# A change to a kernel

A Trainium2 kernel in raw Bass. Each change is traced through the code before it is run; then its result is given, and at the end why.

## The inputs

From the reference program:

~~~python
D_MODEL = 1024
BATCH = 1
SEQ = 256
DEPTH = 1
N_HEADS_ATTN = 8
HEAD_DIM = 64
D_ATTN = N_HEADS_ATTN * HEAD_DIM
Q_BLOCK = 128
D_SSM = D_MODEL // 2
SSM_GROUP = 16
N_SSM_GROUPS = D_SSM // SSM_GROUP
SSM_STATE = 64
DT_MIN = 1e-3
DT_MAX = 1e-1
N_EXPERT_GROUPS = 4
EXPERTS_PER_GROUP = 8
N_EXPERTS = N_EXPERT_GROUPS * EXPERTS_PER_GROUP
TOP_K = 2
D_EXPERT = D_MODEL // 4
D_IN_PROJ = 3 * D_ATTN + N_HEADS_ATTN + D_SSM + 2 * D_MODEL
EPS = 1e-6
NEG_INF = -1e30
DEPTH_2 = 2
N_MIXERS = 2
MEM_LEN = 256
MEM_HEADS = 4
MEM_WIDTH = MEM_HEADS * HEAD_DIM
MIX_WIDTH = D_MODEL - MEM_WIDTH
CONV_WIDTH = 31
MOBA_HEADS = MIX_WIDTH // HEAD_DIM
MOBA_BLOCK = 256
MOBA_TOPK = 3
Q_CHUNK = 64
N_GROUPS = 4
EXPERT_TOPK = 2
D_EXPERT_2 = 512
LN_EPS = 1e-5
DEEPNORM_ALPHA = (2 * DEPTH_2) ** 0.25
DEEPNORM_BETA = (8 * DEPTH_2) ** -0.25
N_CONV_LAYERS = (DEPTH_2 + 1) // 2
N_MOBA_LAYERS = DEPTH_2 // 2
_drawn_inputs = setup_inputs
def setup_inputs(seed=0):
    out = dict(first_inputs(seed))
    for name, value in second_inputs(seed + 1).items():
        if name != "x":
            out[name + "_2"] = value
    return out
def setup_inputs(seed=0):
    import zlib
    import numpy as np
    out = dict(_drawn_inputs(seed))
    spreads = {}
    factors = {'norm_mix_g': 3.116,
     'q_norm_g': 8.0,
     'k_norm_g': 5.363,
     'ssm_A_re': 64.0,
     'ssm_B_re': 3.074,
     'ssm_C_re': 2.871,
     'b_router_group': 12.714,
     'b_router_expert': 14.719,
     'conv_dw_b_2': 5.36,
     'conv_ln_g_2': 74.06,
     'conv_ln_b_2': 71.112,
     'b_rg_2': 7.703,
     'b_re_2': 21.683,
     'norm_ffn_g': 3.304}
    for name, (base, spread) in spreads.items():
        noise = np.random.default_rng([zlib.crc32(name.encode()), seed]).standard_normal(out[name].shape)
        drawn = base * np.exp(spread * noise) if base else spread * noise
        out[name] = __import__('jax').numpy.asarray(drawn.astype(out[name].dtype))
    for name, factor in factors.items():
        out[name] = (out[name] * factor).astype(out[name].dtype)
    return out
~~~

## The kernel

This version passes the check below. Parts that the changes do not touch are left out, as marked.

~~~python
from collections import namedtuple
from contextlib import ExitStack
import numpy as np
import concourse.bass as bass
from concourse import mybir
ALU = mybir.AluOpType
ACT = mybir.ActivationFunctionType
AX = mybir.AxisListType
F32 = mybir.dt.float32
I32 = mybir.dt.int32
P = 128
D = 1024
KD = D // P
# ... lines 14 to 16 left out
NE, NG, EPG = 32, 4, 8
NR = NG + NE
TOP_K = 2
GROUP = {"e1": 4, "e2": 2, "e3": 2}
CAPS = {e: P // x for e, x in GROUP.items()}
STEPS = {e: NE // x for e, x in GROUP.items()}
PASSES = {e: T // c - 1 for e, c in CAPS.items()}
ITEMS = {e: TOP_K * T // c for e, c in CAPS.items()}
NOVF = max(ITEMS.values())
# ... lines 26 to 38 left out
KEYS_AT, VALUES_AT = 2, 3
TAPS = 31
MIX = 768
# ... lines 42 to 68 left out
CHUNKS = [n for part in STREAM for n in part] + ["memkv"]
PLACES = ((0, 1, 2), (3, 4, 5, 0, 2, 1), (0, 1, 2, 3, 4, 5))
FIRST_LOADS = {"e1": (0, 1, 2, 3, 4, 5, 10, 11, 6, 7, 8, 9), "e2": (3, 4, 5, 0, 2, 1), "e3": (1, 2, 3, 4, 0, 5)}
def build(nc, ins, out):
    ctx = ExitStack()
    with ctx:
        _build(ctx, nc, ins, out)
def _build(ctx, nc, ins, out):
# ... lines 77 to 79 left out
    def flag(name):
        if name not in sems:
            sems[name] = ctx.enter_context(nc.semaphore(name))
        return sems[name]
# ... lines 84 to 87 left out
    x_sb = sb("x_sb", [P, TH, D])
# ... lines 89 to 95 left out
    before = sb("before", [P, P])
# ... lines 97 to 100 left out
    rows = sb("rows", [P, 2, D])
# ... lines 102 to 128 left out
    h_tok = at(0, TH, D)
# ... lines 130 to 176 left out
    xh = at(0, TH, D)
# ... lines 178 to 195 left out
    mem_tok = at(9216, TH, D)
# ... lines 197 to 223 left out
    square_junk = at(14336, D)
    qk_sq = at(13312, TH, 1024)
    tiles = {"e1": (S, Sw, SwT, xg, sg, hT, PT_buf[:, :, :, :].rearrange("p a b t -> p (a b t)"), at(8992, 256)),
             "e2": (nF[:, :].rearrange("p (a h c) -> p a h c", a=1, h=TH), at(11648, 2, TH, P), vec[:, 512:768], at(12160, 1, KD, P),
                    vec[:, 0:512], at(13184, 4, P), at(14208, D), at(13696, 512))}
    tiles["e3"] = tiles["e2"]
    rest = (tiles["e2"][6], at(13184, D))
    r_over = at(10656, NE, max(PASSES.values()))
# ... lines 232 to 234 left out
    def router_tiles(home):
        def part(off, *dims):
            a = home[:, off:off + int(np.prod(dims))]
            return a if len(dims) == 1 else a.rearrange("p (a b) -> p a b", b=dims[1])
        return RouterTiles(part(0, TH, NR), part(72, TH, NG), part(80, TH, NG),
                           *(part(88 + 8 * n, TH, NG) for n in range(4)),
                           *(part(120 + 2 * n, TH) for n in range(13)),
                           *(part(160 + 64 * n, TH, NE) for n in range(6)),
                           part(600, NE), part(640, 2 * NOVF + 2), part(680, NOVF),
                           *(part(700 + NE * n, NE) for n in range(3)),
                           *(part(800 + NOVF * NE * n, NOVF, NE) for n in range(2)),
                           *(part(1824 + NE // 2 * n, NE // 2) for n in range(2)),
                           part(544, TH, 8), part(560, TH))
    routed = {"e1": router_tiles(at(8192, 1856)), "e2": router_tiles(rows[:, :, :].rearrange("p r d -> p (r d)"))}
# ... lines 249 to 289 left out
    use2("F")
# ... lines 291 to 327 left out
    plan_moe("e2")
    before_moe["e2"] = list(uses)
    plan_turn("x3T", 4)
    for th in range(TH):
        use2("mv1", th)
    use2("qm3")
    for n in range(3):
        use2("mq", n)
    plan_attention("at3m", 4)
    for n in range(3):
        use2("mk", n)
    for th in range(TH):
        use(("mv0", th), th)
    plan_attention("at3", 12, 1)
    for n in range(4):
        use(("res3", n), (0, 1, 4, 5)[n])
    plan_moe("e3")
    before_moe["e3"] = list(uses)
    def open_bank(pe, *name):
        b, m = plan[name]
        if m:
            pe.wait_ge(bank_free[b], m)
        return b
    def close_bank(ins, *name):
        ins.then_inc(bank_full[plan[name][0]], 1)
    def full(eng, *name):
        b, m = plan[name]
        eng.wait_ge(bank_full[b], m + 1)
        return psum[:, b, :]
    def read_out(ins, *name):
        ins.then_inc(bank_free[plan[name][0]], 1)
    def evacuated(eng, *name):
        b, m = plan[name]
        eng.wait_ge(bank_free[b], m + 1)
    last_use = {"u": ("u", 1), "q": ("q", 1), "k": ("k", 1), "v": ("v", 1), "glu": ("glu", 1), "pa": ("pa", 3),
                "ps": ("ps", 3), "wo0": ("res1", 3), "wo1": ("res1", 3), "c3": ("qm2",),
                "w2o0": ("res2", 3), "w2o1": ("res2", 3), "m0": ("mq", 1), "m1": ("mk", 0), "m2": ("mk", 2),
                "m3": ("mv0", 1), "m4": ("qm3",), "w3o0": ("res3", 3), "w3o1": ("res3", 3)}
    for n in range(4):
        last_use[f"g{n}"] = ("gate", 2 * n + 1)
    for n in range(3):
        last_use[f"c{n}"] = ("conv", 2 * n + 1)
    EXTRA_SLOT = 2 * NSLOT
    ROWS_SLOT = EXTRA_SLOT + 4
    X_SLOT = ROWS_SLOT + 1
    ARENA_SLOTS = (X_SLOT + 1, X_SLOT + 2)
    UP_SLOT = ARENA_SLOTS[-1] + 1
    ALL_SLOTS = UP_SLOT + 1
    loaded = [flag(f"loaded{s}") for s in range(ALL_SLOTS)]
    used = [flag(f"used{s}") for s in range(ALL_SLOTS)]
    loads, moe_uses = [0] * ALL_SLOTS, [0] * ALL_SLOTS
    holder = [None] * NSLOT
    where, moe_loads, moe_used, moe_after = {}, {}, {}, {}
    for part, (names, width) in enumerate(zip(STREAM, (3, NSLOT, NSLOT))):
        for n, c in enumerate(names):
            s = PLACES[part][n % width]
            where[c] = (s, loads[2 * s], holder[s] or (moe_uses[2 * s], moe_uses[2 * s + 1]))
            loads[2 * s] += 1
            holder[s] = c
        e = f"e{part + 1}"
        moe_loads[e], moe_used[e], moe_after[e] = list(loads), list(moe_uses), list(holder)
        holder = [None] * NSLOT
        for s in range(ALL_SLOTS):
            if s >= ROWS_SLOT and s != UP_SLOT:
                n = 0 if part else 4
            elif part:
                n = 8 if s // 2 in (0, 1, EXTRA_SLOT // 2, EXTRA_SLOT // 2 + 1) or s in (2 * UP_AHEAD, UP_SLOT) else 16
            else:
                n = 4 if s in (6, 7, 8, 9) else 8 * (s < EXTRA_SLOT)
            loads[s] += n
            moe_uses[s] += n
    def load_chunk(sp, c):
        s, _, prior = where[c]
        if isinstance(prior, str):
            full(sp, *last_use[prior])
        else:
            for half in range(2):
                if prior[half]:
                    sp.wait_ge(used[2 * s + half], prior[half] + SEED)
        sp.dma_start(ring[:, s, :], ins["stream"][CHUNKS.index(c)]).then_inc(loaded[2 * s], 16)
    def chunk(pe, c, inner):
        s, before_, _ = where[c]
        pe.wait_ge(loaded[2 * s], 16 * (before_ + 1))
        return ring[:, s, :].rearrange("p (k n) -> p k n", n=inner)
    def moe_slots(e, u):
        if e == "e1":
            return ([((6, ROWS_SLOT)[u], 1, 0), ((7, X_SLOT)[u], 1, 0)] + [((8 + n, ARENA_SLOTS[n])[u], 1, 0) for n in range(2)]
                    + [(hs, 2, u) for hs in (10, 11, 0, 1, 4, 5, 2, 3)])
        return [((2 * w, EXTRA_SLOT + 2 * w)[u], 1, 0) for w in range(2)] + [(2 * w, 2, u) for w in range(2, 6)]
    def moe_view(e, hs):
        if hs == ROWS_SLOT:
            return rows[:, :, :].rearrange("p r d -> p (r d)")
        if hs in ARENA_SLOTS:
            return at(4096 + 2048 * ARENA_SLOTS.index(hs), 2048)
        if hs == X_SLOT:
            return x_sb[:, :, :].rearrange("p h d -> p (h d)")
        return ring[:, hs // 2, (hs % 2) * 2048:(hs % 2) * 2048 + (2 if e == "e1" else 4) * 1024]
    def half_slot(e, u, w, half):
        if w == UP_AHEAD and half == 0:
            return (2 * w, UP_SLOT)[u], 1, 0
        hs, per, at_u = moe_slots(e, u)[w]
        return hs + half, per, at_u
    def last_half(e, u, w):
        hs, per, at_u = moe_slots(e, u)[w]
        return hs + (e != "e1"), per, at_u
    def half_view(hs):
        if hs == UP_SLOT:
            return at(8192, SLOT // 2)
        return ring[:, hs // 2, (hs % 2) * 2048:(hs % 2 + 1) * 2048]
    def moe_steps(e):
        return [e + n for n in (("_sel",) + (() if e == "e1" else ("_tok",)) + ("_gd", "_d21", "_split")) + (() if e == "e1" else ("_rest0", "_rest1", "_parts")) + ("_items",) + (("_tap_col",) if e == "e1" else ())]
    def normed(ln, e):
        return [ln + "_add0", ln + "_add1", ln + "_var0", e + "_tok0", ln + "_add2", ln + "_add3", ln + "_var1", e + "_tok1a"]
    milestones = {
        "vec": ["x_ms0", "h_tok0", "x_ms1", "h_tok1", "ssm_adt", "ssm_angle", "ssm_powers2", "ssm_state0",
                "ssm_state1", "qk_ms", "f_abs", "qk_tok", "logf"] + [f"ssm_state{n}" for n in range(2, 2 * NQ)] + ["y_ssm", "x1_0", "x1_1", "x1_ms0", "e1_tok0", "x1_2", "x1_3", "x1_ms1", "e1_tok1a", "e1_tok"] + moe_steps("e1")
        + ["e1_sum", "x2_0", "e1_sum1", "x2_1"] + [f"glu_in{n}" for n in range(MT - 1)] + ["conv_done", "conv_off1", "conv_off2", f"glu_in{MT - 1}"]
        + [f"conv_off{n}" for n in range(VEC_TILES + 1, MT)] + ["conv_sum", "sq_sum", "conv_var"]
        + normed("ln21", "e2") + moe_steps("e2") + ["e2_sum", "ln22_var0", "ln22_off0", "x3_0", "ln22_var1", "ln22_off1", "x3_1"] + normed("ln31", "e3") + moe_steps("e3")
# ... lines 447 to 462 left out
    def before_layer(e, name):
        return sum(per_step[name] * (STEPS[x] + (name in ahead)) for x in GROUP if x < e)
    SEED = 1
    def moe_wait(eng, e, name, value):
        eng.wait_ge(flag("moe_" + name), value + (before_layer(e, name) + SEED))
    heads_before = {"at1": 0, "at2": 8, "at3m": 12, "at3": 16}
    def attn_wait(eng, name, what, value):
        per_unit = 1 if what == "logits" else 2
        eng.wait_ge(flag("attn_" + what), per_unit * (value + heads_before[name]))
    def attention_unit(n, causal):
        return n // 2, n % 2, (P if causal and n % 2 == 0 else T)
    OVF_PE = 5
    OVF_VEC = 11
    block = ctx.enter_context(nc.Block())
    small_sem = flag("constants_loaded")
    NSMALL = 2
    @block.sync
    def _(sp):
        for th in range(TH):
            sp.dma_start(x_sb[:, th, :], ins["x"][th * P:(th + 1) * P, :]).then_inc(flag(f"x_loaded{th}"), 16)
        sp.dma_start(vec[:, :], ins["vec"]).then_inc(flag("vec_loaded"), 16)
        first = ins["stream"][CHUNKS.index("u")]
        sp.dma_start(ring[:, where["u"][0], 0:SLOT // 2], first[:, 0:SLOT // 2]).then_inc(flag("u_first_rows"), 16)
        sp.dma_start(ring[:, where["u"][0], SLOT // 2:SLOT], first[:, SLOT // 2:SLOT]).then_inc(loaded[2 * where["u"][0]], 16)
        for jj in range(4):
            r = slice(32 * jj, 32 * jj + 32)
            for c_ in range(2):
                own = ins["b_blk"][c_].rearrange("p (q j) s -> p q j s", q=NQ)[r, :, jj, :]
                sp.dma_start(b_rows[r, c_, :, :], own).then_inc(flag("b_loaded"), 16)
        sp.dma_start(wf[:, :, :], ins["wf"]).then_inc(small_sem, 16)
        sp.dma_start(brow[:, :], ins["brow"].partition_broadcast(P)).then_inc(small_sem, 16)
        sp.dma_start(gain_rows[:, :], ins["rows"][0:7, :].rearrange("r (k p) -> (r k) p", p=P)).then_inc(flag("gain_rows"), 16)
        sp.dma_start(wr[:, :, :], ins["wr"][0]).then_inc(flag("router_w1"), 16)
        for c in STREAM[0][1:]:
            load_chunk(sp, c)
        for part, e in enumerate(("e1", "e2", "e3")):
            if part == 0:
                full(sp, "y", NQ - 1)
                sp.dma_start(wr_own, ins["wr"][1]).then_inc(flag("router_w2"), 16)
            base = moe_used[e]
            X = GROUP[e]
            last = STEPS[e] // 2 - 1
            def load_group(u, step, i, more=True, freed_first=False):
                slots = moe_slots(e, u)
                if e == "e1":
                    def four_gates_behind():
                        for w in range(X):
                            hs = moe_slots(e, 1 - u)[w][0]
                            sp.wait_ge(used[hs], i + (base[hs] + u + SEED))
# ... lines 512 to 521 stand in the diff
                def gates_behind():
                    for half in range(2):
                        for w in range(2):
                            hs = moe_slots(e, 1 - u)[w][0]
                            sp.wait_ge(used[hs + half], i + (base[hs + half] + u + SEED))
                            load_half(w, hs + half, step + 1, half)
                    hs = half_slot(e, 1 - u, UP_AHEAD, 0)[0]
                    sp.wait_ge(used[hs], i + (base[hs] + u + SEED))
                    load_half(UP_AHEAD, hs, step + 1, 0)
                if more and freed_first:
                    gates_behind()
                for part_ in range(1, 3):
                    for half in range(2):
                        for w in (2 * part_, 2 * part_ + 1):
                            if (w, half) != (UP_AHEAD, 0):
                                hs, per, at_u = half_slot(e, u, w, half)
                                sp.wait_ge(used[hs], i * per + (base[hs] + at_u + SEED))
                                load_half(w, hs, step, half)
                if more and not freed_first:
                    gates_behind()
            def load_half(w, hs, step, half):
                expert = step * X + w % X
                src = ins[e + ("_gate", "_up", "_down")[w // X]][expert, :, half * 2048:(half + 1) * 2048]
                sp.dma_start(half_view(hs), src).then_inc(loaded[hs], 16)
            def load_expert(w, hs, step):
                expert = step * X + w % X
                sp.dma_start(moe_view(e, hs), ins[e + ("_gate", "_up", "_down")[w // X]][expert, :, :]).then_inc(loaded[hs], 16)
            def load_next_gates():
                for half in range(2):
                    for w in range(2):
                        hs = moe_slots(e, 1)[w][0] + half
                        if base[hs]:
                            sp.wait_ge(used[hs], base[hs] + SEED)
                        load_half(w, hs, 1, half)
            if e == "e3":
                load_next_gates()
            w_mem = ins["stream"][CHUNKS.index("memkv")].rearrange("p (k n) -> p k n", n=512)
            def load_early():
                full(sp, "at1", "pv", 3)
                load_expert(0, ROWS_SLOT, 1)
                full(sp, "memT", 3)
                sp.dma_start(w_memv, w_mem[:, :, 256:512]).then_inc(flag("mem_w_loaded"), 16)
            for n, w in enumerate(FIRST_LOADS[e]):
                if e == "e2" and n == 4:
                    sp.wait_ge(flag("conv_out"), MT)
                    load_next_gates()
# ... lines 568 to 572 left out
                if e == "e1":
                    load_expert(w, hs, 0)
# ... lines 575 to 582 left out
            if e == "e1":
                for w, hs in zip((2, 3), ARENA_SLOTS):
                    load_expert(w, hs, 1)
# ... lines 586 to 588 left out
                load_expert(1, X_SLOT, 1)
            if e == "e1":
# ... lines 591 to 595 left out
                load_group(1, STEPS[e] - 1, last, more=False)
            else:
                for n in range(1, STEPS[e]):
                    load_group(n % 2, n, n // 2, more=n < STEPS[e] - 1, freed_first=n <= 2 * ORDER_TURNS)
            if e == "e3":
                after(sp, "vec", "e3_items")
                for r in range(2):
                    sp.dma_start(rows[:, r, :], ins["rows"][7 + r:8 + r, :].partition_broadcast(P)).then_inc(flag("rows7"), 16)
            after(sp, "vec", e + "_items")
            n = sp.value_load(ovf[0:1, 2 * NOVF:2 * NOVF + 1], min_val=0, max_val=ITEMS[e])
            with sp.If(n > 0):
                with sp.Fori(0, n) as k:
                    expert = sp.value_load(ovf[0:1, bass.ds(k + NOVF, 1)], min_val=0, max_val=NE - 1)
                    for w in range(3):
                        hs, per, _ = moe_slots(e, 0)[w * X]
                        for hs_ in (hs,) if e == "e1" else (hs, hs + 1):
                            sp.wait_ge(used[hs_], moe_used[e][hs_] + STEPS[e] // 2 * per + SEED)
                        sp.wait_ge(flag(e + "_ovf_pe"), k * OVF_PE + (2, 2, 4)[w])
                        sp.dma_start(moe_view(e, hs), ins[e + ("_gate", "_up", "_down")[w]][expert, :, :]).then_inc(
                            flag(e + f"_ovf_loaded{w}"), 16)
                sp.wait_ge(flag("moe_sum_ready"), int(e[1]))
            if part < 2:
                for c in STREAM[part + 1]:
# ... lines 619 to 621 left out
        for cols, name in ((slice(0, 512), "x_final1"), (slice(512, D), "x_final")):
            after(sp, "vec", name)
            sp.dma_start(out[P:2 * P, cols], x_sb[:, 1, cols]).then_inc(flag("stored"), 16)
        sp.wait_ge(flag("stored"), 48)
    @block.gpsimd
    def _(po):
# ... lines 628 to 634 left out
        step(po.affine_select(out=ident[:, :], in_=ident[:, :], compare_op=ALU.not_equal, fill=1.0, base=0,
                              pattern=[[-1, P]], channel_multiplier=1))
# ... lines 637 to 651 left out
        step(po.affine_select(out=before[:, :], in_=before[:, :], compare_op=ALU.is_gt, fill=0.0, base=0,
                              pattern=[[1, P]], channel_multiplier=-1))
# ... lines 654 to 699 left out
        def centred_router(n):
            w = routers[n - 1]
            evacuated(po, f"e{n - 1}sums")
            step(po.tensor_scalar(wr_sums[:, 0:NR], wr_sums[:, 0:NR], -1.0 / D, None, ALU.mult))
# ... lines 704 to 720 left out
        for cols in (slice(0, PAD), slice(SPAN - STACK, SPAN)):
            step(po.memset(spans[:, :, cols], 0.0))
# ... lines 723 to 726 left out
    def _(pe):
# ... lines 728 to 748 left out
        def to_T(w, cols, name, rhs, K=KD):
            b = open_bank(pe, *name)
            for n, c in enumerate(cols):
# ... lines 752 to 763 left out
        def attention(name, heads, qT, kT, v, causal, forget=False, between=iter(()), fill=lambda n: 4):
            nbuf, buf = buffers(name)
            LAG = nbuf // 2
            for n in range(heads + LAG + 1):
                if n < heads:
                    p, th, W = attention_unit(n, causal)
                    banks = [open_bank(pe, name, "score", n, j) for j in range(2)]
                    for j, b in enumerate(banks):
                        r = slice(j * HD, (j + 1) * HD)
# ... lines 773 to 775 left out
                    if forget:
                        for j, b in enumerate(banks):
                            r = slice(j * HD, (j + 1) * HD)
# ... lines 779 to 805 left out
        def to_T_steps(w, cols, name, rhs, K=KD, at_once=1):
            b = open_bank(pe, *name)
            for n, c in enumerate(cols):
                for k in range(K):
                    last = mm(psum[:, b, n * T:(n + 1) * T], w[:, k, c * P:(c + 1) * P], rhs[:, k, :],
                              start=(k == 0), stop=(k == K - 1))
                    if (n, k) == (len(cols) - 1, K - 1):
# ... lines 813 to 822 left out
        def residual(name, chunks, lhs, e, tok):
            w = [chunk(pe, c, D) for c in chunks]
# ... lines 825 to 841 left out
        def moe(e, tok):
            S, Sw, SwT, xg, sg, hT, og, hh = tiles[e]
            F = 2 if e == "e1" else 4
            FW = F * P
            X, CAP, OV = GROUP[e], CAPS[e], OVF_VEC
            lbase = moe_loads[e]
# ... lines 848 to 899 left out
            close_bank(last, e + "count")
            b = open_bank(pe, e + "rank")
            mm(copies(b, 0, NE), before[:, :], repeated(sel[:, 0, :], NE), start=True, stop=True)
            mm(copies(b, 1, NE), ones[:, :], repeated(sel[:, 0, :], NE), start=True, stop=False)
            last = mm(copies(b, 1, NE), before[:, :], repeated(sel[:, 1, :], NE), start=False, stop=True)
            close_bank(last, e + "rank")
            if e != "e3":
                close_bank(column_sums(1), e + "sums")
            if e != "e1":
                after(pe, "vec", e + "_tok")
                residual_start(3)
            idle_products(1, {"e1": 0, "e2": 0, "e3": 2}[e])
            for b in (4, 7):
                pe.wait_ge(bank_free[b], before_moe[e][b])
            def gather(par, half):
                for k in range(4):
                    for th in range(TH):
                        last = mm(psum[:, (4, 7)[half], k * P:(k + 1) * P], tok[:, th, (4 * half + k) * P:(4 * half + k + 1) * P],
                                  S[:, par, th, :], start=(th == 0), stop=(th == TH - 1))
                last.then_inc(flag(("moe_gathA", "moe_gathB")[half]), 1)
            def gather_parts(par, half):
                if e == "e1":
                    return gather(par, half)
                after(pe, "vec", e + "_parts")
                for k in range(4):
                    cols = slice((4 * half + k) * P, (4 * half + k + 1) * P)
                    for n in range(3):
                        for th in range(TH):
                            last = mm(psum[:, (4, 7)[half], k * P:(k + 1) * P], parts[n][th][:, cols], S_half[:, par, th, :],
                                      start=(n == 0 and th == 0), stop=(n == 2 and th == TH - 1))
                last.then_inc(flag(("moe_gathA", "moe_gathB")[half]), 1)
            moe_wait(pe, e, "S", 1)
            gather(0, 0)
            gather(0, 1)
            after(pe, "vec", e + "_split")
            for b in (5, 6):
                pe.wait_ge(bank_free[b], before_moe[e][b])
            def memory_keys():
                wait_T("memT")
                pe.wait_ge(flag("mem_w_loaded"), 2 * 16)
                to_T(w_memk, (0, 1), ("memk",), memT)
            def memory_values():
                b = open_bank(pe, "memv")
                for th in range(TH):
                    for k in range(KD):
# ... lines 945 to 951 stand in the diff
                views = [moe_view(e, s[0]) for s in slots]
                if e != "e1":
                    chosen = pe.value_load(split[0:1, 0, bass.ds(i * 2 + u, 1)], min_val=0, max_val=SLOT)
                    up_chosen = pe.value_load(split[0:1, 1, bass.ds(i * 2 + u, 1)], min_val=0, max_val=6 * SLOT) if u else chosen
# ... lines 956 to 961 stand in the diff
                    memory_keys()
                if values:
                    memory_values()
                moe_wait(pe, e, "xgA", c(1))
                for g in range(2):
                    if keys and g == 0:
                        evacuated(pe, "memk")
                    if values and g == 1:
                        evacuated(pe, "memv")
                    if g == 0:
                        moe_wait(pe, e, "hT", c(0))
                    else:
                        moe_wait(pe, e, "SwT", c(0))
                    for x in range(X):
                        arrived(X * g + x)
                    wv = [views[X * g + x].rearrange("p (k n) -> p k n", k=KD) for x in range(X)]
                    for k in range(KD):
                        if g == 0 and k == 4:
                            moe_wait(pe, e, "xgB", c(1))
                        if e != "e1" and k == 4:
                            for x in range(X):
                                arrived(X * g + x, 1)
                        for n in blocks:
                            r = slice(n * BLOCK, (n + 1) * BLOCK)
                            if e == "e1":
                                w = wv[n][:, k, :]
                            elif n:
                                w = half_view(half_slot(e, u, X * g + (n == 1), k // 4)[0])[:, k % 4 * FW:(k % 4 + 1) * FW]
                            else:
                                w = ring_flat[:, bass.ds((up_chosen if g and k < 4 else chosen) + (first_at[g] + k * FW), FW)]
                            last = mm(psum[r, 5 + g, 0:FW], xg[:, u % PICKED[e], k, r], w, start=(k == 0), stop=(k == KD - 1))
                            if e == "e1" and k == KD - 1:
                                last.then_inc(used[slots[X * g + n][0]], 1)
                            elif e != "e1" and k % 4 == 3 and n in (1, 3):
                                last.then_inc(used[half_slot(e, u, X * g + (n == 1), k // 4)[0]], 1)
                moe_wait(pe, e, "S", c(4, 2))
                moe_wait(pe, e, "outA", c(0))
                gather_parts(1 - u, 0)
                moe_wait(pe, e, "h", c(1))
                for f in range(F):
                    last = pe.transpose(psum[:, 5, f * P:(f + 1) * P], hh[:, f * P:(f + 1) * P], ident[:, :])
                last.then_inc(flag("moe_T"), 1)
                moe_wait(pe, e, "outB", c(0))
                gather_parts(1 - u, 1)
                for th in range(TH):
                    last = pe.transpose(psum[:, 6, th * P:(th + 1) * P], Sw[:, u, th, :], ident[:, :])
                last.then_inc(flag("moe_Sw"), 1)
                moe_wait(pe, e, "hT", c(1))
# ... lines 1010 to 1016 stand in the diff
                    elif half == 0:
                        for x in range(X):
                            arrived(2 * X + x, 1)
                    for f in fs:
                        for n in blocks:
                            r = slice(n * BLOCK, (n + 1) * BLOCK)
                            if e == "e1":
                                w = wv[n][:, f, half * 512:(half + 1) * 512]
                            elif n:
                                w = wv[n == 1][:, f, half * 512:(half + 1) * 512]
# ... lines 1027 to 1033 stand in the diff
                        last.then_inc(flag("moe_down"), 1)
                moe_wait(pe, e, "SwT", c(1))
                moe_wait(pe, e, "outA", c(1))
                for th in range(TH):
                    for half in range(2):
                        if half and th == 0:
                            moe_wait(pe, e, "outB", c(1))
                        last = mm(psum[:, 2 * th + half, :], SwT[:, th * P:(th + 1) * P], og[:, half * 512:(half + 1) * 512],
                                  start=False, stop=False, skip_group_check=True)
                        if half == 0:
                            last.then_inc(flag("moe_scattered_bank"), 1)
# ... lines 1045 to 1051 stand in the diff
                        step_(u, i)
            moe_wait(pe, e, "xgA", STEPS[e] + 1)
            moe_wait(pe, e, "xgB", STEPS[e] + 1)
            ovp, ovv = flag(e + "_ovf_pe"), flag(e + "_ovf_vec")
            after(pe, "vec", e + "_items")
            n = pe.value_load(ovf[0:1, 2 * NOVF:2 * NOVF + 1], min_val=0, max_val=ITEMS[e])
            with pe.If(n > 0):
                with pe.Fori(0, n) as k_:
                    pe.wait_ge(ovv, k_ * OV + 4)
                    for half, b in enumerate((4, 7)):
                        for k in range(4):
                            for th in range(TH):
                                mm(psum[:, b, k * P:(k + 1) * P], tok[:, th, (4 * half + k) * P:(4 * half + k + 1) * P],
                                   S[:, 0, th, :], start=(th == 0), stop=(th == TH - 1))
                    for th in range(TH):
                        last = pe.transpose(psum[:, 6, th * P:(th + 1) * P], Sw[:, 0, th, :], ident[:, :])
                    last.then_inc(ovp, 1)
                    pe.wait_ge(ovv, k_ * OV + 7)
                    for g in range(2):
                        pe.wait_ge(flag(e + f"_ovf_loaded{g}"), k_ * 16 + 16)
                        wv = moe_view(e, moe_slots(e, 0)[X * g][0]).rearrange("p (k n) -> p k n", k=KD)
                        for k in range(KD):
                            last = mm(psum[:, 5 + g, 0:FW], xg[:, 0, k, :], wv[:, k, :], start=(k == 0), stop=(k == KD - 1))
                    last.then_inc(ovp, 1)
                    pe.wait_ge(ovv, k_ * OV + 8)
                    for f in range(F):
                        last = pe.transpose(psum[:, 5, f * P:(f + 1) * P], hh[:, f * P:(f + 1) * P], ident[:, :])
                    last.then_inc(ovp, 1)
                    pe.wait_ge(ovv, k_ * OV + 9)
                    pe.wait_ge(flag(e + "_ovf_loaded2"), k_ * 16 + 16)
                    wv = moe_view(e, moe_slots(e, 0)[2 * X][0]).rearrange("p (k n) -> p k n", n=D)
                    for half, b in enumerate((4, 7)):
                        for f in range(F):
                            last = mm(psum[:, b, :], hT[:, f, :], wv[:, f, half * 512:(half + 1) * 512], start=(f == 0), stop=(f == F - 1))
                    last.then_inc(ovp, 1)
                    pe.wait_ge(ovv, k_ * OV + OV)
                    for half in range(2):
                        for th in range(TH):
                            last = mm(psum[:, 2 * th + half, :], SwT[:, th * P:(th + 1) * P], og[:, half * 512:(half + 1) * 512],
                                      start=False, stop=False, skip_group_check=True)
                    last.then_inc(ovp, 1)
                    pe.wait_ge(ovp, k_ * OVF_PE + 2 * OVF_PE)
            moe_wait(pe, e, "scattered", STEPS[e])
            pe.sem_inc(flag("moe_sum_ready"), 1)
            if e == "e2":
# ... lines 1097 to 1116 left out
        def ssm_in(q):
            for jj in range(4):
                open_bank(pe, "bu", q, 2 + jj)
            for c_ in range(2):
                for jj in range(4):
                    r = slice(32 * jj, 32 * jj + 32)
# ... lines 1123 to 1174 left out
        b = open_bank(pe, "F")
        for th in range(TH):
            last = pe.transpose(psum[:, b, 8 * th:8 * th + 8], f_sum[:, th * P:(th + 1) * P], ident[0:8, 0:8])
        close_bank(last, "F")
# ... lines 1179 to 1194 left out
        def glu_and_ssm():
# ... lines 1196 to 1201 left out
            for n in range(4):
                yield from to_T_steps(chunk(pe, "ps", D), (2 * n, 2 * n + 1), ("ps", n), y_ssm, 4, 2)
# ... lines 1204 to 1212 left out
        w = chunk(pe, "pa", D)
# ... lines 1214 to 1247 left out
        w2o = [chunk(pe, c, D) for c in ("w2o0", "w2o1")]
# ... lines 1249 to 1316 left out
        def values_and_outputs():
# ... lines 1318 to 1327 left out
            w3o.extend(chunk(pe, c, D) for c in ("w3o0", "w3o1"))
# ... lines 1329 to 1339 left out
        def values(s, h):
# ... lines 1341 to 1344 left out
        attention("at3", 12, qT3, lambda p: kT3[:, p, :], values, True,
# ... lines 1346 to 1357 left out
    def _(ac):
# ... lines 1359 to 1390 left out
        def moe(e):
            S, Sw, SwT, xg, sg, hT, og, hh = tiles[e]
            r = routed[e]
            F = 2 if e == "e1" else 4
            FW = F * P
            X = GROUP[e]
# ... lines 1397 to 1413 left out
            if e == "e1":
                ac.dma_start(wr[:, :, :], ins["wr"][2]).then_inc(flag("router_w3"), 16)
# ... lines 1416 to 1420 left out
            def step_(u, i):
                def c(k, per=1):
                    return i * (2 * per) + (u * per + k)
                hs, per, at_u = last_half(e, u, X - 1)
                ac.wait_ge(used[hs], i * per + (moe_used[e][hs] + at_u + 1 + SEED))
                act(sg[:, 0:FW], psum[:, 5, 0:FW], ACT.Silu).then_inc(flag("moe_silu"), 1)
                moe_wait(ac, e, "gathA", c(2))
                gathered(1 - u)
                moe_wait(ac, e, "T", c(1))
                act(hT[:, 0:F, :], psum[:, 5, 0:FW].rearrange("p (f c) -> p f c", f=F), ACT.Copy).then_inc(flag("moe_hT"), 1)
                moe_wait(ac, e, "down", c(1))
                act(og[:, 0:512], psum[:, 4, :], ACT.Copy).then_inc(flag("moe_outA"), 1)
            if e == "e1":
                for n in range(STEPS[e]):
                    if n == KEYS_AT:
                        src = full(ac, "memk")
                        copy_out(("memk",), mem_k[:, :, :], src.rearrange("p (a t) -> p a t", a=2))
                    step_(n % 2, n // 2)
            else:
                with ac.Fori(0, STEPS[e] // 2) as i:
                    for u in range(2):
                        step_(u, i)
# ... lines 1443 to 1457 left out
        def take_T(name, which=(1, 3)):
# ... lines 1459 to 1485 left out
        step(act(f_e, f_abs, ACT.Exp, scale=-1.0))
        step(act(f_l, f_e, ACT.Ln, bias=1.0))
# ... lines 1488 to 1499 left out
        src = full(ac, "F")
        copy_out(("F",), Ft, src[:, 0:16].rearrange("p (a h) -> p a h", a=2))
# ... lines 1502 to 1528 left out
        ac.dma_start(gain, ins["rows"][0:1, :].partition_broadcast(P)).then_inc(flag("gain_loaded"), 16)
        ac.dma_start(mem_tok, ins["mem"].rearrange("(h p) d -> p h d", p=P)).then_inc(flag("mem_loaded"), 16)
        for th in range(TH):
# ... lines 1532 to 1539 left out
            step(act(rms_r[:, th:th + 1], rms_r[:, th:th + 1], ACT.Sqrt, scale=1.0 / D))
# ... lines 1541 to 1544 left out
        def load_rows(a):
            for r in range(2):
                ac.dma_start(rows[:, r, :], ins["rows"][a + r:a + r + 1, :].partition_broadcast(P)).then_inc(flag(f"rows{a}"), 16)
        after(ac, "vec", "e1_sum")
        for th in range(TH):
            if th:
                after(ac, "vec", "e1_sum1")
            step(act(x_sb[:, th, 512:D], psum[:, 2 * th + 1, :], ACT.Copy))
# ... lines 1553 to 1574 left out
        for n in range(1, MT):
            after(ac, "vec", f"conv_off{n}")
            cols = slice(n if n > 1 else 0, n + 1)
            act(sq[:, cols, :], conv[:, cols, :], ACT.Square).then_inc(flag("conv_sq"), 1)
        after(ac, "vec", "conv_var")
        step(act(rstd, rstd, ACT.Sqrt, bias=eps))
# ... lines 1581 to 1584 left out
        def layer_norm(name, e=None):
            for th in range(TH):
# ... lines 1587 to 1593 left out
                if name == "ln22":
                    after(ac, "vec", f"ln22_off{th}")
                    step(act(x_sb[:, th, 512:D], psum[:, 2 * th + 1, :], ACT.Identity, bias=ln_off[:, th:th + 1], scale=ln_r[:, th:th + 1]))
# ... lines 1597 to 1624 left out
        moe_wait(ac, "e3", "scattered_bank", 2 * STEPS["e3"])
        junk_at = lambda hf: at(512 * hf, 512)
        step(act(junk_at(0), psum[:, 2, :], ACT.Identity, scale=-1.0 / D, accum_out=tail_s[:, 0:1]))
# ... lines 1628 to 1630 left out
        moe_wait(ac, "e3", "scattered", STEPS["e3"])
        step(act(junk_at(1), psum[:, 3, :], ACT.Identity, scale=-1.0 / D, accum_out=tail_s[:, 1:2]))
# ... lines 1633 to 1637 left out
        step(act(ln_r[:, 1:2], tail_s[:, 5:6], ACT.Sqrt, scale=1.0 / D, bias=tail_s[:, 7:8]))
        finish(ac, "act", "ln32_std1")
    @block.vector
    def _(ve):
# ... lines 1642 to 1726 left out
        def centred(a, th, cols):
            xh_ = x_sb[:, th, cols]
            step(stt(out=xh_, in0=xh_, scalar=bn2[:, th, 0:1], in1=rows[:, 0, cols], op0=ALU.subtract, op1=ALU.mult))
        def shifted(th, cols):
            xh_ = x_sb[:, th, cols]
            step(stt(out=xh_, in0=xh_, scalar=ln_r[:, th:th + 1], in1=rows[:, 1, cols], op0=ALU.mult, op1=ALU.add))
        whole, halves = slice(0, D), (slice(0, D // 2), slice(D // 2, D))
        def residual_norm(name, ln, a, e):
            for th in range(TH):
# ... lines 1736 to 1752 left out
                else:
                    for cols in halves:
                        centred(a, th, cols)
# ... lines 1756 to 1758 left out
        def residual_rms():
            for th in range(TH):
# ... lines 1761 to 1765 left out
                step(ts(r_, half_ms[:, 2 * th:2 * th + 1], half_ms[:, 2 * th + 1:2 * th + 2], 1e-6 * D, ALU.add, ALU.add))
# ... lines 1767 to 1771 left out
                for cols, name_ in zip(halves, ("_tok1a", "_tok") if th else (None, "_tok0")):
                    step(stt(out=xh[:, th, cols], in0=x_sb[:, th, cols], scalar=r_, in1=gain[:, cols], op0=ALU.mult, op1=ALU.mult))
                    if name_:
                        tell("e1" + name_)
        def sum_ready(e):
            moe_wait(ve, e, "scattered0", STEPS[e])
            tell(e + "_sum")
        def rest_ready(e):
            moe_wait(ve, e, "scattered", STEPS[e])
# ... lines 1781 to 1799 left out
        def moe(e):
            S, Sw, SwT, xg, sg, hT, og, hh = tiles[e]
            r = routed[e]
            F = 2 if e == "e1" else 4
            FW = F * P
            X, CAP, OV, EXTRA = GROUP[e], CAPS[e], OVF_VEC, PASSES[e]
            last = STEPS[e] // 2 - 1
# ... lines 1807 to 1956 left out
            def step_(u, n, i, first=False):
                places(1 - u, n + 1)
                shares_of(1 - u, n + 1)
                if first and e != "e1":
                    thirds()
                hs, per, at_u = last_half(e, u, 2 * X - 1)
                ve.wait_ge(used[hs], i * per + (moe_used[e][hs] + at_u + 1 + SEED))
                moe_wait(ve, e, "silu", n + 1)
                tt(hh[:, 0:FW], sg[:, 0:FW], psum[:, 6, 0:FW], ALU.mult).then_inc(flag("moe_h"), 1)
                moe_wait(ve, e, "gathB", n + 2)
                gathered(1 - u)
                moe_wait(ve, e, "Sw", n + 1)
                ve.tensor_copy(SwT[:, :], psum[:, 6, 0:T]).then_inc(flag("moe_SwT"), 1)
                hs, per, at_u = last_half(e, u, 3 * X - 1)
                ve.wait_ge(used[hs], i * per + (moe_used[e][hs] + at_u + 1 + SEED))
                ve.tensor_copy(og[:, 512:1024], psum[:, 7, :]).then_inc(flag("moe_outB"), 1)
            step_(0, 0, 0, first=True)
# ... lines 1974 to 2001 left out
            if e == "e1":
# ... lines 2003 to 2010 left out
                for n in range(1, STEPS[e]):
                    if n == VALUES_AT:
                        src = full(ve, "memv")
                        read_out(ve.tensor_copy(mem_v[:, :, :], src.rearrange("p (a t) -> p a t", a=2)), "memv")
                    step_(n % 2, n, n // 2)
            else:
                with ve.Fori(0, last) as i:
                    step_(1, i * 2 + 1, i)
                    step_(0, i * 2 + 2, i + 1)
                step_(1, STEPS[e] - 1, last)
            ovp, ovv = flag(e + "_ovf_pe"), flag(e + "_ovf_vec")
            n = ve.value_load(ovf[0:1, 2 * NOVF:2 * NOVF + 1], min_val=0, max_val=ITEMS[e])
            with ve.If(n > 0):
                moe_wait(ve, e, "scattered", STEPS[e])
                with ve.Fori(0, n) as k_:
# ... lines 2026 to 2042 left out
                    ve.tensor_copy(hT[:, 0:F, :], psum[:, 5, 0:FW].rearrange("p (f c) -> p f c", f=F)).then_inc(ovv, 1)
# ... lines 2044 to 2047 left out
        for th in range(TH):
            r_ = rms_r[:, th:th + 1]
            after(ve, "act", f"x_sq{th}")
            step(ts(r_, rms_ms[:, th:th + 1], 1.0 / D, 1e-6, ALU.mult, ALU.add))
# ... lines 2052 to 2066 left out
        step(stt(out=sc(7), in0=sc(6), scalar=-TWO_PI_HI, in1=s_th, op0=ALU.mult, op1=ALU.add))
        step(stt(out=sc(7), in0=sc(6), scalar=-TWO_PI_LO, in1=sc(7), op0=ALU.mult, op1=ALU.add))
        step(ts(sc(5), sc(7), SIN_MAX, -SIN_MAX, ALU.min, ALU.max))
        step(stt(out=sc(6), in0=sc(5), scalar=-1.0, in1=sc(5), op0=ALU.mult, op1=ALU.min))
# ... lines 2071 to 2100 left out
        for c_ in range(2):
# ... lines 2102 to 2106 left out
            for o in range(2):
                r = slice(o * HD, (o + 1) * HD)
# ... lines 2109 to 2126 left out
        def ssm_states(q, between=lambda: None):
            js = slice(4 * q, 4 * q + 4)
# ... lines 2129 to 2183 left out
        step(stt(out=f_abs, in0=f_raw, scalar=-1.0, in1=f_raw, op0=ALU.mult, op1=ALU.max))
# ... lines 2185 to 2192 left out
        step(stt(out=f_log, in0=f_raw, scalar=0.0, in1=f_l, op0=ALU.min, op1=ALU.subtract))
# ... lines 2194 to 2201 left out
        evacuated(ve, "F")
# ... lines 2203 to 2372 left out
        moe_wait(ve, "e3", "scattered_bank", 2 * STEPS["e3"] - 1)
# ... lines 2374 to 2377 left out
        for th in range(TH):
            if th:
                after(ve, "act", "ln32_squares1")
            for hf, cols in enumerate(halves):
                mean, op = (tail_s[:, 2:3], ALU.add) if th else (bn2[:, 0, 0:1], ALU.subtract)
                step(stt(out=x_sb[:, th, cols], in0=psum[:, 2 * th + hf, :], scalar=mean, in1=rows[:, 0, cols], op0=op, op1=ALU.mult))
# ... lines 2384 to 2387 left out
            else:
                for cols, name in zip(halves, ("x_final1", "x_final")):
                    shifted(th, cols)
# ... lines 2391 to 2406 left out
def _layout(a):
    w_in = a["w_in"][0]
    chunks = {"u": _tiles(w_in, 1544, 2056), "q": _tiles(w_in, 0, 512), "k": _tiles(w_in, 512, 1024),
              "v": _tiles(w_in, 1024, 1536), "glu": _tiles(a["w_glu"][0], 0, 512),
              "pa": _tiles(a["w_proj_attn"][0], 0, D), "ps": _tiles(a["w_proj_ssm"][0], 0, D),
# ... lines 2412 to 2414 left out
    for name, w in (("wo", a["w_out"][0]), ("w2o", a["w_o_2"][0]), ("w3o", a["w_o_2"][1])):
        for n in range(2):
            chunks[f"{name}{n}"] = _tiles(w[512 * n:512 * (n + 1)], 0, D)
    cw = a["conv_w_in_2"][0]
    for n in range(3):
        cols = [cw[:, c + P * (2 * n + m):c + P * (2 * n + m + 1)] for m in range(2) for c in (0, MIX)]
        chunks[f"c{n}"] = _tiles(np.concatenate(cols, 1), 0, 512)
# ... lines 2422 to 2457 left out
    for e, (g, u, d) in (("e1", (a["w_expert_gate"][0], a["w_expert_up"][0], a["w_expert_down"][0])),
                         ("e2", tuple(a[n][0].reshape(NE, *a[n].shape[3:]) for n in ("w_gate_2", "w_up_2", "w_down_2"))),
                         ("e3", tuple(a[n][1].reshape(NE, *a[n].shape[3:]) for n in ("w_gate_2", "w_up_2", "w_down_2")))):
        out[e + "_gate"], out[e + "_up"], out[e + "_down"] = _experts(g), _experts(u), _experts(d)
    return {n: np.ascontiguousarray(v) for n, v in out.items()}
def kernel(**inputs):
# ... lines 2464 to 2468 left out
    out = nc.dram_tensor("out_x", (T, D), F32, kind="ExternalOutput").ap()
    build(nc, named, out)
    r = _run(nc, [{f"in_{n}": v for n, v in arrays.items()}], core_ids=[0])
    return r.results[0]["out_x"].reshape(1, T, D)
~~~

## The check

Each version is built for the chip and then run in the instruction-level simulator with its race detector on. The run must end, and the outputs must be finite and agree with the reference within bounds. A version can fail by a data race, a semaphore race, a deadlock, NaN or inf, wrong values, a read of memory that it has not written, or a refusal by the build. The simulator fills memory that was never written with NaN and refuses most reads of bytes that still belong to an earlier tile.

## Change 1, to the kernel above

~~~diff
--- before.py
+++ after.py
@@ -512,10 +512,17 @@
                             load_expert(w, hs, step + 1)
                     if more and freed_first:
                         four_gates_behind()
+                    final = not more
                     for w, (hs, per, at_u) in enumerate(slots):
                         if w >= X:
                             sp.wait_ge(used[hs], i * per + (base[hs] + at_u + SEED))
-                            load_expert(w, hs, step)
+                            if not (final and w >= 2 * X):
+                                load_expert(w, hs, step)
+                    if final:
+                        for f in range(2):
+                            for w in range(2 * X, 3 * X):
+                                hs, cols = slots[w][0], slice(f * D, (f + 1) * D)
+                                sp.dma_start(moe_view(e, hs)[:, cols], ins[e + "_down"][step * X + w % X, :, cols]).then_inc(flag(f"final_down{w}") if f else loaded[hs], 16)
                     if more and not freed_first:
                         four_gates_behind()
                     return
@@ -945,7 +952,7 @@
                         last = mm(psum[:, b, th * 256:(th + 1) * 256], memT[:, k, th * P:(th + 1) * P], w_memv[:, k, :],
                                   start=(k == 0), stop=(k == KD - 1))
                 close_bank(last, "memv")
-            def step_(u, i, keys=False, values=False):
+            def step_(u, i, keys=False, values=False, final=False):
                 def c(k, per=1):
                     return i * (2 * per) + (u * per + k)
                 slots = moe_slots(e, u)
@@ -956,6 +963,9 @@
                     first_at = (NSLOT * SLOT if u else 0, 2 * SLOT)
                 blocks = (0, 1, 2, 3) if e == "e1" else (0, 2, 3, 1)
                 def arrived(w, half=0):
+                    if e == "e1" and half:
+                        pe.wait_ge(flag(f"final_down{w}"), 16)
+                        return
                     hs, per, at_u = slots[w] if e == "e1" else half_slot(e, u, w, half)
                     pe.wait_ge(loaded[hs], i * (16 * per) + 16 * (lbase[hs] + at_u + 1))
                 if keys:
@@ -1010,7 +1020,7 @@
                 for x in range(X):
                     arrived(2 * X + x)
                 wv = [views[2 * X + x].rearrange("p (k n) -> p k n", n=D) for x in range(X)]
-                for fs, half in ([(range(F), 0), (range(F), 1)] if e == "e1" else
+                for fs, half in ([((0,), 0), ((0,), 1), ((1,), 0), ((1,), 1)] if final else [(range(F), 0), (range(F), 1)] if e == "e1" else
                                  [((0, 1), 0), ((0, 1), 1), ((2, 3), 0), ((2, 3), 1)]):
                     if 0 in fs:
                         moe_wait(pe, e, ("xgA", "xgB")[half], c(2))
@@ -1027,7 +1037,7 @@
                             else:
                                 w = ring_flat[:, bass.ds(chosen + (4 * SLOT + f * D + half * 512), 512)]
                             last = mm(psum[r, (4, 7)[half], :], hT[:, f, r], w, start=(f == 0), stop=(f == F - 1))
-                            if half and f == fs[-1] and (e == "e1" or n in (1, 3)):
+                            if half and f == fs[-1] and (f == F - 1 if e == "e1" else n in (1, 3)):
                                 hs = slots[2 * X + (n if e == "e1" else n == 1)][0]
                                 last.then_inc(used[hs + (f == 3)], 1)
                     if half == 0 and F - 1 in fs:
@@ -1045,7 +1055,7 @@
                     last.then_inc(flag(("moe_scattered0", "moe_scattered")[th]), 1)
             if e == "e1":
                 for n in range(STEPS[e]):
-                    step_(n % 2, n // 2, n == KEYS_AT, n == VALUES_AT)
+                    step_(n % 2, n // 2, n == KEYS_AT, n == VALUES_AT, n == STEPS[e] - 1)
             else:
                 with pe.Fori(0, STEPS[e] // 2) as i:
                     for u in range(2):
~~~

### Trace

1. The hunks in order.
 - Hunk 1, sync queue, `load_group` for e1: `final = not more`. In that call the down weights (w = 8..11) are no longer loaded inside the loop. They go afterwards as two column halves each, the first on `loaded[hs]` and the second on new flags `final_down8`..`final_down11`.
 - Hunk 2: PE `step_` gains `final=False`.
 - Hunk 3: `arrived(w, 1)` for e1 waits on `final_down{w}` ≥ 16.
 - Hunk 4: the final e1 down product runs (f0,h0), (f0,h1), (f1,h0), (f1,h1) on banks 4 and 7.
 - Hunk 5: the e1 `used` increment is conditioned on `f == F - 1`.
 - Hunk 6: the e1 loop passes `n == STEPS[e] - 1`.

2. Which sync call pairs with which PE step? `GROUP["e1"]` is 4, so `STEPS["e1"]` = 8. The printed call is `load_group(1, STEPS[e] - 1, last, more=False)` with last = 3, hence u = 1, step = 7, i = 3. PE's final call is n = 7, which is u = 1, i = 3. The five lines before the sync call are left out. They hold the earlier calls, but each of those must leave the next step's gates loaded, which is what `more` does; the verdict rests on the printed call. The two sides agree on step 7.

3. Slots and bytes. `moe_slots("e1", 1)` gives w = 8..11 as hs 4, 5, 2, 3 with per 2 and at_u 1. `moe_view` gives 2048 columns of a ring half. F = 2 and D = 1024, so `cols` is 0:1024 for f = 0 and 1024:2048 for f = 1, covering the slot exactly. PE reads `views[2 * X + x].rearrange("p (k n) -> p k n", n=D)` and takes `wv[n][:, f, ...]`: f = 0 touches only columns 0:1024 and f = 1 only the rest. The source `[step * X + w % X, :, cols]` names experts 28..31 with the same column range as the destination, matching the earlier whole load `[expert, :, :]`. No column is lost or swapped.

4. Can a half be written while step 6 still reads the slot? The loop still executes `sp.wait_ge(used[hs], i * per + (base[hs] + at_u + SEED))` for every w ≥ 4, so `used` must reach base + 6 + 1 + 1 = base + 8 for hs 4, 5, 2, 3. Only the load is skipped. Both halves are issued after all four waits on the same sequencer, and a DMA does not begin before its issuing queue passes those waits. Step 6 is the seventh use, so base + SEED + 7 = base + 8 is exactly its release. That overwrite is ordered.

5. Does moving the waits ahead of the loads make a cycle? The load for w = 8 now also waits on w = 11's release. All four releases come from step 6's (f = 1, half = 1) products, in n = 0..3 order, and need nothing from step 7. The up loads w = 4..7 are issued before those waits, as they were. The queue advances.

6. Semaphore counts on `loaded[4]`, `[5]`, `[2]`, `[3]`. PE waits for `i * (16 * per) + 16 * (lbase[hs] + at_u + 1)` = 96 + 16·lbase + 32, eight loads after lbase. The final group contributes one 16 per slot, from f = 0, so the total is still eight loads. The f = 1 DMA goes to its own flag. The Trainium skill's DMA page warns that two DMAs in flight sharing one semaphore can satisfy a wait early; here each in-flight half has its own, and 16 is the full count. Later `loads` totals for parts 2 and 3 stay valid, since nothing extra lands on `loaded`.

7. Are the new flags met once and under matching names? `flag(f"final_down{w}")` is written with w in `range(2 * X, 3 * X)` = 8..11. PE calls `arrived(2 * X + x, 1)` with x = 0..3, the same 8..11. `flag` memoises by name, so both engines get one object whichever asks first. Each has one DMA and one wait for 16. Four more semaphores are used out of the 256 on the core, of which some are reserved; the full count cannot be formed from printed lines, though the slots and banks account for 42 + 16.

8. Is the f = 1 wait actually reached before the f = 1 reads? Final list by hand:
 - ((0,), 0): `0 in fs`, so wait xgA, c(2) = 9, then four products n = 0..3 with `start=True`.
 - ((0,), 1): wait xgB at 9, four products on bank 7.
 - ((1,), 0): 0 is absent, so `elif half == 0` runs the four `final_down` waits, then products with `stop=True`; `F - 1 in fs` increments `moe_down`.
 - ((1,), 1): no wait, but the same engine has already passed the `final_down` waits.
 Every second-half read is behind its DMA.
 For a non-final e1 step `range(F)` always contains 0, so the `elif` never fires there.

9. Does interleaving break accumulation? Bank 4 and bank 7 groups are open together, but a `start` clears bits only in its own bank and the quadrants it writes, by the Trainium skill's PSUM page. Blocks r are 32 rows, one quadrant each, and every (bank, block) pair sees f0 with start, then f1 with stop. Each sum has the same two terms in the same order as before.

10. `moe_down` now follows the xgB wait: does that deadlock? Vector's `gathered(1 - u)` follows `moe_h` and `gathB`, both of which come before the down products on PE; it waits for no `moe_down`. Scalar waits `moe_down` only before `og[:, 0:512]`, after its hT write. After the down products PE waits `outA`, fed by that copy. There is no loop.

11. Are bank reads and slot releases still signalled once, and late enough? Non-final e1: fs[-1] = 1 = F - 1, so the new condition changes nothing. Final: at ((0,), 1), f = 0 equals fs[-1] but f ≠ F - 1, so there is no increment; at ((1,), 1) each n increments `used` once. Without that guard Vector could have read bank 7 half summed. Its wait on `last_half(e, u, 11)`, hs 3, is met by n = 3 at f = 1, and matmuls complete in program order, so the bank is complete. Bank 4's copy likewise follows the last f1 product.

12. Who next overwrites slots 2..5? The overflow load waits `moe_used + STEPS//2 * per + SEED` = +8 +1, and stream chunks wait both halves' `used`. Both thresholds need the final releases, which follow the `final_down` waits, so even the second DMA's write is ordered before any overwrite.

13. Python and the other stages: e2 and e3 call `step_` without `final` and keep their lists; `arrived` takes its new branch only for e1; sync's `final` is local to the e1 branch. These paths are unaltered.

14. Weighing: no fault was found. The riskiest new access is the PE read of columns 1024:2048 in step 7; `arrived(2 * X + x, 1)` under `elif half == 0` closes it, while `f == F - 1` protects bank 7 and slot reuse. The remaining doubt is in unprinted e1 load calls and the total semaphore count. The forecast is a pass.

Verdict before the run: it passes the check (chance of passing: 92 in 100).

### Result

The version passed the check. It also gave the right result on a Trainium2 chip.

## Why change 1 passed

A near version failed with a semaphore race:

~~~text
SemaphoreRace: PE (I-3486) waits for semaphore $120 loaded4 >= 192, which can be met by SP (I-324) (incremented it to 192) and also by SP (I-328) (incremented it to 208): on hardware the wait may pass after either.
~~~

From that version to this one:

~~~diff
--- before.py
+++ after.py
@@ -374,5 +374,4 @@
     UP_SLOT = ARENA_SLOTS[-1] + 1
     ALL_SLOTS = UP_SLOT + 1
-    E1_DOWN_SLOTS = (2, 3, 4, 5)
     loaded = [flag(f"loaded{s}") for s in range(ALL_SLOTS)]
     used = [flag(f"used{s}") for s in range(ALL_SLOTS)]
@@ -396,5 +395,5 @@
             else:
                 n = 4 if s in (6, 7, 8, 9) else 8 * (s < EXTRA_SLOT)
-            loads[s] += n + (part == 0 and s in E1_DOWN_SLOTS)
+            loads[s] += n
             moe_uses[s] += n
     def load_chunk(sp, c):
@@ -524,5 +523,5 @@
                             for w in range(2 * X, 3 * X):
                                 hs, cols = slots[w][0], slice(f * D, (f + 1) * D)
-                                sp.dma_start(moe_view(e, hs)[:, cols], ins[e + "_down"][step * X + w % X, :, cols]).then_inc(loaded[hs], 16)
+                                sp.dma_start(moe_view(e, hs)[:, cols], ins[e + "_down"][step * X + w % X, :, cols]).then_inc(flag(f"final_down{w}") if f else loaded[hs], 16)
                     if more and not freed_first:
                         four_gates_behind()
@@ -965,10 +964,9 @@
                 blocks = (0, 1, 2, 3) if e == "e1" else (0, 2, 3, 1)
                 def arrived(w, half=0):
-                    if e == "e1":
-                        hs, per, at_u = slots[w]
-                        pe.wait_ge(loaded[hs], i * (16 * per) + 16 * (lbase[hs] + at_u + 1 + half))
-                    else:
-                        hs, per, at_u = half_slot(e, u, w, half)
-                        pe.wait_ge(loaded[hs], i * (16 * per) + 16 * (lbase[hs] + at_u + 1))
+                    if e == "e1" and half:
+                        pe.wait_ge(flag(f"final_down{w}"), 16)
+                        return
+                    hs, per, at_u = slots[w] if e == "e1" else half_slot(e, u, w, half)
+                    pe.wait_ge(loaded[hs], i * (16 * per) + 16 * (lbase[hs] + at_u + 1))
                 if keys:
                     memory_keys()
~~~

The riskiest place is how PE learns that each half of a final e1 down weight has landed. The near version's `arrived` waited on `loaded[hs]` at `i * (16 * per) + 16 * (lbase[hs] + at_u + 1 + half)`, while both halves were issued with `.then_inc(loaded[hs], 16)`, with no wait between them. The message shows that pair: the wait `loaded4 >= 192` can be met by SP I-324 (to 192) or I-328 (to 208). The ids lie four apart, which matches the four slots of one `f` pass, so they are likely the f = 0 and f = 1 loads of hs 4.

The rule is in the message and in the Trainium skill's DMA page: engines finish independently, so +1s from the later transfer can fill the count before the first half has fully landed.

This version sends f = 1 to `flag(f"final_down{w}") if f else loaded[hs]`, and `arrived(w, 1)` waits there for 16. Thus `loaded[hs]` again has one transfer in flight, and its per-slot total returns to 8, matching the dropped `E1_DOWN_SLOTS` term. The later overwrites of slots 2 to 5 still stand behind the `used` releases, which PE gives only after passing the `final_down` waits.

The trace in hindsight. Step 6 decided it: it gave each in-flight half its own semaphore and kept eight loads on `loaded[hs]`, which is exactly what the near version lacked. Its sum 96 + 16·lbase + 32 gives the message's 192 with lbase 4.

Step 2 assumed what five left-out lines hold for the earlier e1 loads, step 7 counted only part of the semaphores and did so with `NSLOT` not printed, and step 10 relied on the unprinted body of `gathered`. The passing check settles those doubts for the simulator; the right result on the chip is a separate observation.

To carry over. When one load is split into two DMAs so that the consumer can start on the first part, check that the parts do not share a semaphore while both are in flight, and that later cumulative counts on the old semaphore still match.
